# A change to a kernel

A Trainium2 kernel in Tile for eight cores. Each change is traced through the code before it is run; then its result is given, and at the end why.

## The inputs

From the reference program:

~~~python
D_MODEL = 1024
BATCH = 1
SEQ = 1024
DEPTH = 2
N_HEADS = D_MODEL // 128
QK_NOPE_DIM = 64
QK_ROPE_DIM = 32
QK_HEAD_DIM = QK_NOPE_DIM + QK_ROPE_DIM
V_HEAD_DIM = 64
ATTN_WIDTH = N_HEADS * V_HEAD_DIM
Q_LORA_RANK = D_MODEL // 4
KV_LORA_RANK = D_MODEL // 4
ROPE_THETA = 10000.0
Q_BLOCK = 128
FOURIER_WIDTH = D_MODEL // 2
FOURIER_GROUP_DIM = 128
N_FOURIER_GROUPS = FOURIER_WIDTH // FOURIER_GROUP_DIM
N_BRANCHES = 2
NORM_EPS = 1e-6
IN_WIDTH = (Q_LORA_RANK + KV_LORA_RANK + QK_ROPE_DIM + ATTN_WIDTH
            + 2 * FOURIER_WIDTH + N_BRANCHES * D_MODEL)
kernel_name = "hybrid_mla_fourier_gated_encoder"
_drawn_inputs = setup_float32
def setup_float32(seed: int = 0) -> dict:
    key = jax.random.key(0)
    ks = jax.random.split(key, 14)
    L, D = DEPTH, D_MODEL
    def nrm(k, shape, fan_in):
        return jax.random.normal(k, shape, jnp.float32) * fan_in ** -0.5
    def gain(k, shape):
        return 1.0 + 0.05 * jax.random.normal(k, shape, jnp.float32)
    return {
        "x": jax.random.normal(ks[0], (BATCH, SEQ, D), jnp.float32),
        "norm_g": gain(ks[1], (L, D)),
        "w_in": nrm(ks[2], (L, D, IN_WIDTH), D),
        "q_latent_g": gain(ks[3], (L, Q_LORA_RANK)),
        "kv_latent_g": gain(ks[4], (L, KV_LORA_RANK)),
        "w_uq": nrm(ks[5], (L, Q_LORA_RANK, N_HEADS * QK_HEAD_DIM), Q_LORA_RANK),
        "w_ukv": nrm(ks[6], (L, KV_LORA_RANK, N_HEADS * (QK_NOPE_DIM + V_HEAD_DIM)), KV_LORA_RANK),
        "q_head_g": gain(ks[7], (L, QK_HEAD_DIM)),
        "k_head_g": gain(ks[8], (L, QK_HEAD_DIM)),
        "w_attn_proj": nrm(ks[9], (L, ATTN_WIDTH, D), ATTN_WIDTH),
        "w_fourier_proj": nrm(ks[10], (L, FOURIER_WIDTH, D), FOURIER_WIDTH),
        "b_merge": 0.1 * jax.random.normal(ks[11], (L, N_BRANCHES, D), jnp.float32),
        "w_out": nrm(ks[12], (L, D, D), D) * (2 * DEPTH) ** -0.5,
    }
def setup_float32(seed=0):
    import zlib
    import numpy as np
    out = dict(_drawn_inputs(seed))
    spreads = {}
    factors = {'norm_g': 4.523,
     'q_latent_g': 8.0,
     'kv_latent_g': 8.0,
     'w_uq': 3.629,
     'w_ukv': 3.277,
     'q_head_g': 8.0,
     'k_head_g': 8.0,
     'w_attn_proj': 3.274,
     'b_merge': 8.0}
    for name, (base, spread) in spreads.items():
        noise = np.random.default_rng([zlib.crc32(name.encode()), seed]).standard_normal(out[name].shape)
        drawn = base * np.exp(spread * noise) if base else spread * noise
        out[name] = __import__('jax').numpy.asarray(drawn.astype(out[name].dtype))
    for name, factor in factors.items():
        out[name] = (out[name] * factor).astype(out[name].dtype)
    return out
def setup_inputs():
    return {k: jnp.asarray(v).astype(jnp.bfloat16) for k, v in setup_float32(0).items()}
~~~

## The kernel

This version passes the check below.

~~~python
from collections import deque
import numpy as np
from concourse import mybir
import concourse.bass as bass
BF = mybir.dt.bfloat16
F32 = mybir.dt.float32
F16 = mybir.dt.float16
FR = mybir.dt.float32r
AF = mybir.ActivationFunctionType
OP = mybir.AluOpType
AX = mybir.AxisListType
GROUPS = [list(range(8))]
EPS = 1e-6
QK_SCALE = 96.0 ** -0.5
def input_shard_spec():
    return {}
def _tables():
    n = np.arange(128)
    t1 = np.zeros((128, 8, 16, 2))
    for r in range(8):
        k2 = r + 8 * np.arange(16)
        a = 2 * np.pi * np.outer(n, k2) / 128
        t1[:, r, :, 0] = np.cos(a)
        t1[:, r, :, 1] = -np.sin(a)
    t1 = t1.reshape(128, 256) / np.sqrt(128)
    a = 2 * np.pi * np.outer(n, n) / 128
    c, s = np.cos(a) / np.sqrt(128), np.sin(a) / np.sqrt(128)
    t2 = np.concatenate([c, -s, s, c], axis=1)
    tw = np.zeros((8, 128, 2, 128))
    for pid in range(8):
        for j1 in range(8):
            for q in range(16):
                k = pid + 8 * q + 128 * np.arange(8)
                th = 2 * np.pi * j1 * k / 1024
                cols = q + 16 * np.arange(8)
                tw[pid, j1 * 16 + q, 0, cols] = np.cos(th)
                tw[pid, j1 * 16 + q, 1, cols] = np.sin(th)
    tw *= 0.5 / np.sqrt(8)
    inv = 10000.0 ** (-np.arange(16) / 16.0)
    cs = np.zeros((8, 128, 64))
    for pid in range(8):
        ang = ((8 * n + pid)[:, None] * inv[None]).astype(np.float64)
        cs[pid] = np.concatenate([np.cos(ang), np.cos(ang), np.sin(ang), np.sin(ang)], axis=1)
    eye = np.eye(128)
    t16 = np.concatenate([t1, t2], axis=1).astype(np.float16)
    e32 = eye.astype(np.float32)
    ctw = np.concatenate([cs.astype(np.float32), tw.reshape(8, 128, 256).astype(np.float16).view(np.float32)], axis=2)
    return t16, ctw, e32
def kernel(tc, ins, outs):
    nc = tc.nc
    T16, CTW, E32 = _tables()
    t16_d = nc.inline_tensor(T16, name="t16_c")
    ctw_d = nc.inline_tensor(CTW, name="ctw_c")
    e32_d = nc.inline_tensor(E32, name="e32_c")
    pid = nc.sync.partition_id()
    ACT, DVE, POOL, PE = nc.scalar, nc.vector, nc.gpsimd, nc.tensor
    with (
        tc.sbuf_pool(name="const", bufs=1) as cst,
        tc.sbuf_pool(name="wgt", bufs=2) as wp,
        tc.sbuf_pool(name="wg", bufs=8) as wgp,
        tc.sbuf_pool(name="act", bufs=1) as sb,
        tc.sbuf_pool(name="pt", bufs=4) as ptp,
        tc.psum_pool(name="ps", bufs=1) as pp,
    ):
        def psW(name, shape=(128, 512), dt=F32):
            return pp.tile(list(shape), dt, name=name, tag="W", bufs=2)
        def psS(name, shape=(128, 512), dt=F32):
            return pp.tile(list(shape), dt, name=name, tag="S", bufs=2)
        def psT(name, shape=(128, 512), dt=F32):
            return pp.tile(list(shape), dt, name=name, tag="T", bufs=2)
        def psO(name, shape=(128, 512), dt=F32):
            return pp.tile(list(shape), dt, name=name, tag="O", bufs=1)
        def psM(name, shape=(128, 512), dt=F32):
            return pp.tile(list(shape), dt, name=name, tag="M", bufs=1)
        ACT.preload_act_table_set("natural_log_exp_and_others")
        xrow = cst.tile([128, 1024], BF, name="xrow")
        x_own = ins["x"][0].rearrange("(r e) d -> e r d", e=8)[bass.ds(pid, 1)].rearrange("o r d -> (o r) d")
        for h in range(2):
            nc.sync.dma_start(out=xrow[:, 512 * h:512 * h + 512], in_=x_own[:, 512 * h:512 * h + 512])
        e32 = cst.tile([128, 128], F32, name="e32")
        ACT.dma_start(out=e32[:], in_=e32_d[:, :])
        vec = cst.tile([48, 128], BF, name="vec")
        ACT.dma_start(out=vec[0:16, :], in_=ins["norm_g"].rearrange("l (k p) -> (l k) p", p=128))
        ACT.dma_start(out=vec[16:48, :], in_=ins["b_merge"].rearrange("l b (k p) -> (l b k) p", p=128))
        vec2 = cst.tile([4, 96], BF, name="vec2")
        POOL.dma_start(out=vec2[0:2, :], in_=ins["q_head_g"][:, :])
        POOL.dma_start(out=vec2[2:4, :], in_=ins["k_head_g"][:, :])
        vec3 = cst.tile([4, 256], BF, name="vec3")
        POOL.dma_start(out=vec3[0:2, :], in_=ins["q_latent_g"][:, :])
        POOL.dma_start(out=vec3[2:4, :], in_=ins["kv_latent_g"][:, :])
        W = [{}, {}]
        gated = {}
        def gate(key, inst):
            info = mybir.DependencyInfo(mybir.DependencyClass.Sync, mybir.DependencyReason.DATA)
            for d in gated.pop(key, []):
                tc.add_manual_dep(d.ins, inst.ins.name, info, reason="weights after the exchange")
        def load_lat(l):
            w = W[l]["lat"] = wp.tile([128, 8, 544], BF, name="w_lat")
            src = ins["w_in"][l].rearrange("(k p) c -> p k c", p=128)
            for i in range(0, 8, 2):
                nc.sync.dma_start(out=w[:, i:i + 2, :], in_=src[:, i:i + 2, 0:544])
        def load_up(l):
            w = W[l]["ukv"] = wp.tile([128, 2, 1024], BF, name="w_ukv")
            src = ins["w_ukv"][l].rearrange("(k p) c -> p k c", p=128)
            for i in range(2):
                nc.sync.dma_start(out=w[:, i, :], in_=src[:, i, :])
            w = W[l]["uq"] = wp.tile([128, 2, 768], BF, name="w_uq")
            src = ins["w_uq"][l].rearrange("(k p) c -> p k c", p=128)
            for i in range(2):
                nc.sync.dma_start(out=w[:, i, :], in_=src[:, i, :])
        items = [(l, nm) for l in range(2) for nm in ("u", "zf", "za", "g0", "g1", "g2", "fp", "g3", "ap", "o0", "o1")]
        ring = {"next": 0, "free": 8}
        COL0 = {"u": 1056, "zf": 1568, "za": 544, "g0": 3104, "g1": 3616, "g2": 2080, "g3": 2592, "o0": 0, "o1": 512}
        HELD = {(0, "g1"): 0, (0, "g2"): 0, (0, "g3"): 0, (0, "fp"): 0, (1, "ap"): 1, (1, "o0"): 1, (1, "o1"): 1}
        def load_ring(l, nm):
            held = gated.setdefault(HELD[(l, nm)], []) if (l, nm) in HELD else []
            if nm in ("fp", "ap"):
                w = wgp.tile([128, 4, 1024], BF, name="w_" + nm, tag="g")
                src = ins["w_fourier_proj" if nm == "fp" else "w_attn_proj"][l].rearrange("(k p) c -> p k c", p=128)
                for i in range(4):
                    for j in range(2):
                        held.append(nc.sync.dma_start(out=w[:, i, 512 * j:512 * j + 512], in_=src[:, i, 512 * j:512 * j + 512]))
            else:
                w = wgp.tile([128, 8, 512], BF, name="w_" + nm, tag="g")
                src = ins["w_out" if nm[0] == "o" else "w_in"][l].rearrange("(k p) c -> p k c", p=128)
                c0 = COL0[nm]
                for i in range(8):
                    held.append(nc.sync.dma_start(out=w[:, i, :], in_=src[:, i, c0:c0 + 512]))
            W[l][nm] = w
        def refill(done=0):
            ring["free"] += done
            while ring["next"] < len(items) and ring["free"] > 0:
                if items[ring["next"]] == (1, "u"):
                    load_lat(1)
                    load_up(1)
                load_ring(*items[ring["next"]])
                ring["next"] += 1
                ring["free"] -= 1
        load_lat(0)
        load_up(0)
        ctw = cst.tile([128, 192], F32, name="ctw")
        nc.sync.dma_start(out=ctw[:], in_=ctw_d[bass.ds(pid, 1)].rearrange("o r d -> (o r) d"))
        cs = ctw[:, 0:64]
        tw = ctw[:, 64:192].bitcast(F16)
        t16 = cst.tile([128, 768], F16, name="t16")
        nc.sync.dma_start(out=t16[:], in_=t16_d[:, :])
        refill()
        T1 = t16[:, 0:256]
        T2re = t16[:, 256:512]
        T2im = t16[:, 512:768]
        idb = cst.tile([128, 128], BF, name="idb")
        DVE.tensor_copy(idb[:], e32[:])
        idr = cst.tile([128, 128], FR, name="idr")
        id2r = cst.tile([128, 128], FR, name="id2r")
        negi = cst.tile([128, 128], BF, name="negi")
        onesb = cst.tile([128, 2], BF, name="onesb")
        DVE.memset(onesb[:], 1.0)
        ones16 = cst.tile([128, 128], F16, name="ones16")
        POOL.memset(ones16[:], 1.0)
        epst = cst.tile([128, 1], F32, name="epst")
        POOL.memset(epst[:], EPS)
        nmp = cst.tile([128, 8, 128], BF, name="nmp")
        POOL.memset(nmp[:], 0.0)
        va = cst.tile([128, 8, 66], F16, name="va")
        POOL.memset(va[:, :, 64:66], 2.0)
        idh = cst.tile([128, 128], F16, name="idh")
        recvK = cst.tile([128, 8, 128], FR, name="recvK")
        recvQ = [cst.tile([128, 8, 64], FR, name="recvQ%d" % h) for h in range(2)]
        recvO = [cst.tile([64, 8, 64], F16, name="recvO%d" % h) for h in range(2)]
        recvFV = cst.tile([128, 8, 16, 12], F16, name="recvFV")
        POOL.tensor_copy(recvK[96:97, :, :], ones16[96:97, :].unsqueeze(1).broadcast_to([1, 8, 128]))
        warm = cst.tile([128, 512], BF, name="warm")
        DVE.memset(warm[:], 0.0)
        wm_ps = psO("wm_ps")
        for i in range(10):
            PE.matmul(wm_ps[:, :], warm[:, 0:128], warm[:], start=True, stop=True)
        vT = cst.tile([128, 48], F32, name="vT")
        hb = cst.tile([128, 32], F32, name="hb")
        xT = sb.tile([128, 8, 128], F32, name="xT", bufs=2)
        def keep_warm():
            PE.matmul(psT("wm_ps")[:, :], warm[:, 0:128], warm[:], start=True, stop=True)
        filler = deque()
        posts = deque()
        def fill(n=1):
            for _ in range(n):
                late = list(posts)
                posts.clear()
                if filler:
                    filler.popleft()()
                for f in late:
                    f()
        tabs = []
        gl = cst.tile([128, 2, 512], BF, name="gl")
        gh = cst.tile([128, 4, 32], BF, name="gh")
        def latent_gain(l, eng):
            g_ps = psW("gl_ps")
            for i in range(2):
                PE.matmul(g_ps[:, 256 * i:256 * i + 256], idb[0:4, 2 * i + l:2 * i + l + 1].broadcast_to([4, 128]), vec3[:, :], start=True, stop=True)
            eng(gl[:, l, :], g_ps[:, :])
        def head_tables():
            h_ps = psT("h_ps", (128, 1024), BF)
            PE.transpose(h_ps[0:96, 0:4], vec2[:, :], idb[0:4, 0:4])
            hg = cst.tile([96, 4], F32, name="hg")
            DVE.tensor_copy(hg[:], h_ps[0:96, 0:4])
            gqk = cst.tile([96, 2], F32, name="gqk")
            DVE.memset(gqk[64:96, :], 1.0)
            DVE.tensor_tensor(gqk[0:64, :], hg[0:64, 0:2], hg[0:64, 2:4], op=OP.mult)
            b_ps = psT("b_ps")
            for i in range(4):
                PE.matmul(b_ps[:, 32 * i:32 * i + 32], idb[0:4, i:i + 1].broadcast_to([4, 128]), vec2[:, 64:96], start=True, stop=True)
            DVE.tensor_copy(gh[:], b_ps[:, 0:128].rearrange("p (a c) -> p a c", c=32))
            for l in range(2):
                tq = cst.tile([128, 64], F32, name="tq_%d" % l)
                tk = cst.tile([128, 64], F32, name="tk_%d" % l)
                for i in range(2):
                    POOL.tensor_tensor(tk[:, 32 * i:32 * i + 32], cs[:, 32 * i:32 * i + 32], gh[:, 2 + l, :], op=OP.mult)
                    POOL.tensor_tensor(tq[:, 32 * i:32 * i + 32], cs[:, 32 * i:32 * i + 32], gh[:, l, :], op=OP.mult)
                tabs.append((gqk, tq, tk))
        with tc.manual_schedule(engines={mybir.EngineType.PE, mybir.EngineType.Activation, mybir.EngineType.DVE}):
            for l in range(2):
                w = W[l]
                gT = vT[:, 8 * l:8 * l + 8]
                hi = sb.tile([128, 8, 128], BF, name="hi")
                lo = sb.tile([128, 8, 128], BF, name="lo")
                sq = sb.tile([128, 8, 128], BF, name="sq")
                lat = psO("lat")
                kp = psM("kp")
                st = sb.tile([128, 16], F32, name="st", bufs=2)
                dg = sb.tile([128, 128], F16, name="dg")
                ms = psW("ms")
                def ms_mm(k):
                    PE.matmul(ms[:, 0:2], sq[:, k, :], onesb[:], start=k == 0, stop=k == 7)
                def lat_kv(k):
                    for part, src in enumerate((hi, lo)):
                        PE.matmul(kp[:, 0:288], src[:, k, :], w["lat"][:, k, 256:544], start=part == 0 and k == 0, stop=part == 1 and k == 7)
                def lat_ql(k):
                    for part, src in enumerate((hi, lo)):
                        PE.matmul(lat[:, 0:256], src[:, k, :], w["lat"][:, k, 0:256], start=part == 0 and k == 0, stop=part == 1 and k == 7)
                def x_hi(k, src):
                    ACT.activation(hi[:, k, :], src[:, k, :], AF.Copy, scale=gT[:, k:k + 1])
                def x_lo(k, src):
                    DVE.scalar_tensor_tensor(lo[:, k, :], src[:, k, :], gT[:, k:k + 1], hi[:, k, :], op0=OP.mult, op1=OP.subtract)
                if l == 0:
                    vT_ps = psT("vT_ps", (128, 1024), BF)
                    PE.transpose(vT_ps[:, 0:48], vec[:, :], idb[0:48, 0:48])
                    DVE.tensor_copy(vT[:], vT_ps[:, 0:48])
                    x_ps = [psS("x_ps", (128, 4, 128), BF) for h in range(2)]
                    for k in range(8):
                        PE.transpose(x_ps[k // 4][:, k % 4, :], xrow[:, 128 * k:128 * k + 128], idb[:])
                    def x_in(k):
                        DVE.tensor_copy(xT[:, k:k + 2, :], x_ps[k // 4][:, k % 4:k % 4 + 2, :])
                    x_in(0)
                    x_in(2)
                    for k in range(8):
                        x_hi(k, xT)
                        x_lo(k, xT)
                        if k in (0, 1):
                            x_in(4 + 2 * k)
                    for h in range(2):
                        POOL.tensor_tensor(sq[:, 4 * h:4 * h + 4, :], xT[:, 4 * h:4 * h + 4, :], xT[:, 4 * h:4 * h + 4, :], op=OP.mult)
                    for k in range(4):
                        lat_kv(k)
                        lat_ql(k)
                    latent_gain(0, ACT.copy)
                    head_tables()
                    DVE.tensor_scalar_mul(hb[:], vT[:, 16:48], 0.5)
                    DVE.tensor_copy(idr[:], e32[:])
                    DVE.tensor_scalar_mul(id2r[:], e32[:], 2.0)
                    DVE.tensor_scalar_mul(negi[:], e32[:], -1.0)
                    DVE.tensor_copy(idh[:], e32[:])
                    lat_kv(4)
                    lat_ql(4)
                    for k in range(5, 7):
                        lat_kv(k)
                        ms_mm(2 * k - 10)
                        ms_mm(2 * k - 9)
                    for k in range(4, 7):
                        ms_mm(k)
                    lat_ql(5)
                else:
                    xn = sb.tile([128, 8, 128], F32, name="xT", bufs=2)
                    x_ps2s = {}
                    def out_mm(k, i0, i1):
                        if i0 == 0:
                            x_ps2s[k] = psS("x_ps2")
                        c = k % 4
                        for i in range(i0, i1):
                            PE.matmul(x_ps2s[k][:, 0:128], W[0]["o%d" % (k // 4)][:, i, 128 * c:128 * c + 128], mT[:, i, :], start=i == 0, stop=i == 7)
                    for k in range(8 + 1):
                        if k < 8:
                            c = k % 4
                            if k == 0:
                                out_mm(0, 0, 6)
                                out_mm(1, 0, 6)
                                out_mm(0, 6, 8)
                            elif k == 1:
                                out_mm(1, 6, 8)
                            else:
                                out_mm(k, 0, 8)
                            x_ps2 = x_ps2s[k]
                            if c == 3:
                                refill(1)
                            DVE.scalar_tensor_tensor(xn[:, k, :], x_ps2[:, 0:128], 0.5, xT[:, k, :], op0=OP.mult, op1=OP.add)
                            x_hi(k, xn)
                            POOL.tensor_tensor(sq[:, k, :], xn[:, k, :], xn[:, k, :], op=OP.mult)
                        if k >= 1:
                            x_lo(k - 1, xn)
                        if k >= 2:
                            lat_kv(k - 2)
                            if k < 7:
                                lat_ql(k - 2)
                    xT = xn
                    lat_ql(5)
                    for k in range(7):
                        ms_mm(k)
                    lat_ql(6)
                lat_kv(7)
                ms_mm(7)
                if l == 0:
                    lat_ql(6)
                lat_ql(7)
                gqk, tq, tk = tabs[l]
                xg = sb.tile([128, 4, 128], F32, name="xg")
                for k in range(4):
                    POOL.tensor_tensor(xg[:, k, :], xT[:, 4 + k, :], gT[:, 4 + k:5 + k].broadcast_to([128, 128]), op=OP.mult)
                rb = sb.tile([128, 128], F32, name="rb")
                cg = sb.tile([128, 512], F32, name="cg")
                chi = sb.tile([128, 512], BF, name="chi")
                clo = sb.tile([128, 512], BF, name="clo")
                scr = sb.tile([128, 768], F32, name="scr")
                KV, QL = slice(256, 512), slice(0, 256)
                cT = sb.tile([128, 8, 128], BF, name="cT")
                def c_T(c_ps, s_, j):
                    src = (chi, clo)[j]
                    for i in range(2):
                        PE.transpose(c_ps[:, 2 * j + i, :], src[:, s_.start + 128 * i:s_.start + 128 * i + 128], idb[:])
                DVE.tensor_tensor(cg[:, KV], kp[:, 0:256], gl[:, l, KV], op=OP.mult)
                ACT.activation(st[:, 0:1], ms[:, 0:1], AF.Ln, scale=1.0 / 1024, bias=epst[:])
                ACT.activation(st[:, 1:2], st[:, 0:1], AF.Exp, scale=-0.5)
                ACT.copy(chi[:, KV], cg[:, KV])
                DVE.tensor_scalar_mul(dg[:], e32[:], st[:, 1:2])
                DVE.tensor_tensor(clo[:, KV], cg[:, KV], chi[:, KV], op=OP.subtract)
                DVE.tensor_tensor(cg[:, QL], lat[:, 0:256], gl[:, l, QL], op=OP.mult)
                ACT.activation(scr[:, 256:512], lat[:, 0:256], AF.Square, accum_out=st[:, 4:5])
                ACT.copy(chi[:, QL], cg[:, QL])
                c_kv = psT("c_kv", (128, 4, 128), BF)
                keep_warm()
                c_T(c_kv, KV, 0)
                rb_ps = psW("rb_ps")
                PE.matmul(rb_ps[:, 0:128], ones16[:], dg[:], start=True, stop=True)
                c_T(c_kv, KV, 1)
                DVE.tensor_copy(cT[:, 0:4, :], c_kv[:, :, :])
                ACT.copy(rb[:], rb_ps[:, 0:128])
                keep_warm()
                DVE.tensor_tensor(clo[:, QL], cg[:, QL], chi[:, QL], op=OP.subtract)
                c_ql = psW("c_ql", (128, 4, 128), BF)
                c_T(c_ql, QL, 0)
                DVE.tensor_scalar(st[:, 2:3], ms[:, 0:1], EPS / 1024, EPS * EPS, op0=OP.mult, op1=OP.add)
                hn = sb.tile([128, 8, 128], F16, name="hn")
                for k in range(4, 8):
                    POOL.tensor_tensor(hn[:, k, :], xg[:, k - 4, :], rb[:], op=OP.mult)
                ACT.activation(scr[:, 0:256], kp[:, 0:256], AF.Square, accum_out=st[:, 3:4])
                kpe = sb.tile([128, 32], F32, name="kpe")
                ACT.activation(kpe[:], kp[:, 256:288], AF.Copy, scale=st[:, 1:2])
                ACT.activation(st[:, 5:6], st[:, 3:4], AF.Ln, scale=1.0 / 256, bias=st[:, 2:3])
                ACT.activation(st[:, 6:7], st[:, 5:6], AF.Exp, scale=-0.5)
                ACT.activation(st[:, 7:8], st[:, 5:6], AF.Exp, scale=-1.0)
                sqp = sb.tile([128, 32], F32, name="sqp")
                ACT.activation(sqp[:], kpe[:], AF.Square, accum_out=st[:, 8:9])
                ukv = w["ukv"][:].rearrange("p k (h c) -> p k h c", c=128)
                k_ps = psT("k_ps")
                for i in range(4):
                    PE.matmul(k_ps[:, :], cT[:, i, :], ukv[:, i % 2, :, 0:64], start=i == 0, stop=i == 3)
                c_T(c_ql, QL, 1)
                DVE.tensor_copy(cT[:, 4:8, :], c_ql[:, :, :])
                v_ps = psO("v_ps")
                for i in range(4):
                    PE.matmul(v_ps[:, :], cT[:, i, :], ukv[:, i % 2, :, 64:128], start=i == 0, stop=i == 3)
                q_ps = [psS("q_ps0"), psS("q_ps1")]
                for b in range(2):
                    for i in range(4):
                        PE.matmul(q_ps[b][:, 0:384], cT[:, 4 + i, :], w["uq"][:, i % 2, 384 * b:384 * b + 384], start=i == 0, stop=i == 3)
                for k in range(4):
                    DVE.scalar_tensor_tensor(hn[:, k, :], xT[:, k, :], gT[:, k:k + 1], rb[:], op0=OP.mult, op1=OP.mult)
                POOL.tensor_scalar(st[:, 9:10], st[:, 4:5], 1.0 / 256, st[:, 2:3], op0=OP.mult, op1=OP.add)
                POOL.tensor_scalar_mul(st[:, 9:10], st[:, 9:10], EPS)
                kA = sb.tile([128, 32], F32, name="kA")
                kB = sb.tile([128, 32], F32, name="kB")
                POOL.tensor_tensor(kA[:], kpe[:], tk[:, 0:32], op=OP.mult)
                POOL.tensor_tensor(kB[:], kpe[:], tk[:, 32:64], op=OP.mult)
                POOL.tensor_tensor(kA[:, 0:16], kA[:, 0:16], kB[:, 16:32], op=OP.subtract)
                POOL.tensor_tensor(kA[:, 16:32], kA[:, 16:32], kB[:, 0:16], op=OP.add)
                ssh = sb.tile([128, 48], F32, name="ssh", bufs=2)
                sqk = sb.tile([128, 512], F32, name="sqk")
                qA = sb.tile([128, 8, 32], F32, name="qA")
                qB = sb.tile([128, 8, 32], F32, name="qB")
                qp = sb.tile([128, 8, 32], F32, name="qp")
                kn = [sb.tile([128, 4, 96], FR, name="kn%d" % b) for b in range(2)]
                qn = [sb.tile([128, 4, 96], FR, name="qn%d" % b) for b in range(2)]
                rk, rq, rkk = ssh[:, 24:32], ssh[:, 32:40], ssh[:, 40:48]
                qh_ = [q_ps[b][:, 0:384].rearrange("p (h c) -> p h c", c=96) for b in range(2)]
                def q_square(b):
                    ACT.activation(scr[:, 384 * b:384 * b + 384], q_ps[b][:, 0:384], AF.Square)
                    ACT.copy(qp[:, 4 * b:4 * b + 4, :], qh_[b][:, :, 64:96])
                    DVE.reduce_sum(ssh[:, 8 + 4 * b:12 + 4 * b], scr[:, 384 * b:384 * b + 384].rearrange("p (h c) -> p h c", c=96), axis=AX.X)
                    hs = slice(4 * b, 4 * b + 4)
                    POOL.tensor_tensor(qA[:, hs, :], qp[:, hs, :], tq[:, 0:32].unsqueeze(1).broadcast_to([128, 4, 32]), op=OP.mult)
                    POOL.tensor_tensor(qB[:, hs, :], qp[:, hs, :], tq[:, 32:64].unsqueeze(1).broadcast_to([128, 4, 32]), op=OP.mult)
                    POOL.tensor_tensor(qA[:, hs, 0:16], qA[:, hs, 0:16], qB[:, hs, 16:32], op=OP.subtract)
                    POOL.tensor_tensor(qA[:, hs, 16:32], qA[:, hs, 16:32], qB[:, hs, 0:16], op=OP.add)
                def q_rs(b):
                    c = slice(4 * b, 4 * b + 4)
                    ACT.activation(ssh[:, 16 + 4 * b:20 + 4 * b], ssh[:, 8 + 4 * b:12 + 4 * b], AF.Ln, scale=1.0 / 96, bias=st[:, 9:10])
                    ACT.activation(ssh[:, 32 + 4 * b:36 + 4 * b], ssh[:, 16 + 4 * b:20 + 4 * b], AF.Exp, scale=-0.5)
                def q_norm(b):
                    hs = slice(4 * b, 4 * b + 4)
                    DVE.tensor_tensor(qn[b][:, :, 0:64], qh_[b][:, :, 0:64], rq[:, hs].unsqueeze(2).broadcast_to([128, 4, 64]), op=OP.mult)
                    DVE.tensor_tensor(qn[b][:, :, 64:96], qA[:, hs, :], rq[:, hs].unsqueeze(2).broadcast_to([128, 4, 32]), op=OP.mult)
                ACT.activation(sqk[:], k_ps[:, :], AF.Square)
                DVE.reduce_sum(ssh[:, 0:8], sqk[:].rearrange("p (h c) -> p h c", c=64), axis=AX.X)
                DVE.tensor_scalar(ssh[:, 0:8], ssh[:, 0:8], st[:, 7:8], st[:, 8:9], op0=OP.mult, op1=OP.add)
                q_square(0)
                ACT.activation(ssh[:, 16:24], ssh[:, 0:8], AF.Ln, scale=1.0 / 96, bias=epst[:])
                ACT.activation(rk, ssh[:, 16:24], AF.Exp, scale=-0.5)
                DVE.tensor_scalar_mul(rkk, rk, st[:, 6:7])
                for b in range(2):
                    hs = slice(4 * b, 4 * b + 4)
                    DVE.tensor_tensor(
                        kn[b][:, :, 0:64], k_ps[:, 256 * b:256 * b + 256].rearrange("p (h c) -> p h c", c=64),
                        rkk[:, hs].unsqueeze(2).broadcast_to([128, 4, 64]), op=OP.mult)
                    DVE.tensor_tensor(
                        kn[b][:, :, 64:96], kA[:].unsqueeze(1).broadcast_to([128, 4, 32]),
                        rk[:, hs].unsqueeze(2).broadcast_to([128, 4, 32]), op=OP.mult)
                q_square(1)
                q_rs(0)
                q_norm(0)
                q_rs(1)
                q_norm(1)
                sendFV = sb.tile([128, 8, 16, 12], F16, name="sendFV")
                sendK = sb.tile([128, 8, 128], FR, name="sendK")
                sendQ = sb.tile([128, 2, 8, 64], FR, name="sendQ")
                us = sb.tile([128, 512], F16, name="us")
                u_ps = psW("u_ps")
                def u_mm(k0, k1):
                    for k in range(k0, k1):
                        PE.matmul(u_ps[:, :], hn[:, k, :], w["u"][:, k, :], start=k == 0, stop=k == 7)
                def zf_unit(c):
                    if c == 0:
                        zf_ps.append(psM("zf_ps"))
                    for k in range(8):
                        PE.matmul(zf_ps[0][:, 128 * c:128 * c + 128], w["zf"][:, k, 128 * c:128 * c + 128], hn[:, k, :], start=k == 0, stop=k == 7)
                zf_ps = []
                def head_T(src, b):
                    t_ps = psT("t_ps", (128, 4, 128), FR)
                    for i in range(4):
                        PE.transpose(t_ps[0:96, i, :], src[b][:, i, :], idr[:])
                    return t_ps[0:96, :, :].bitcast(F32)
                def four1(b):
                    a_ps = psW("a_ps")
                    for i in range(2):
                        PE.matmul(a_ps[:, 256 * i:256 * i + 256], us[:, 128 * (2 * b + i):128 * (2 * b + i) + 128], T1, start=True, stop=True)
                    (ACT.copy if b == 0 else DVE.tensor_copy)(
                        sendFV[:, :, :, 4 * b:4 * b + 4].rearrange("p r c (j i) -> p j r c i", j=2),
                        a_ps[:, :].rearrange("p (j r c i) -> p j r c i", j=2, r=8, i=2))
                zf_unit(0)
                u_mm(0, 2)
                t_ = head_T(kn, 0)
                ACT.copy(sendK[0:96, 0:4, :], t_)
                zf_unit(1)
                t_ = head_T(kn, 1)
                DVE.tensor_copy(sendK[0:96, 4:8, :], t_)
                with tc.collective(replica_groups=GROUPS, shared_outs=[recvK[:]], sems=1, stream="k") as cc:
                    (rv,) = cc.sems
                    inc = cc.remote_dma_broadcast_einops(recvK[0:96], sendK[0:96], remote_sem=rv, rearrange="R p S f -> S p R f")
                    cc.wait_inc(rv, inc, acquire=[recvK[0:96]])
                u_mm(2, 8)
                sq_out = [sendQ[0:96, :, 4 * b:4 * b + 4, :].rearrange("p t h r -> p h t r") for b in range(2)]
                t_ = head_T(qn, 0)
                ACT.activation(sq_out[0], t_.rearrange("p h (t r) -> p h t r", t=2), AF.Copy, scale=gqk[:, l:l + 1])
                ACT.copy(us[:], u_ps[:, :])
                zf_unit(2)
                t_ = head_T(qn, 1)
                DVE.tensor_scalar_mul(sq_out[1], t_.rearrange("p h (t r) -> p h t r", t=2), gqk[:, l:l + 1])
                for h in range(2):
                    with tc.collective(replica_groups=GROUPS, shared_outs=[recvQ[h][:]], sems=1, stream="q%d" % h) as cc:
                        (rv,) = cc.sems
                        inc = cc.remote_dma_broadcast_einops(recvQ[h][0:96], sendQ[0:96, h], remote_sem=rv, rearrange="R p S f -> S p R f")
                        cc.wait_inc(rv, inc, acquire=[recvQ[h][0:96]])
                zf_unit(3)
                ACT.activation(sendFV[:, :, :, 8:12], v_ps[:, :].rearrange("p (h c i) -> p h c i", c=16, i=4), AF.Copy, scale=st[:, 6:7])
                four1(0)
                four1(1)
                with tc.collective(replica_groups=GROUPS, shared_outs=[recvFV[:]], sems=1, stream="fv") as cc:
                    (rv,) = cc.sems
                    inc = cc.remote_dma_broadcast_einops(
                        recvFV[:].rearrange("p s c i -> p s (c i)"), sendFV[:].rearrange("p s c i -> p s (c i)"),
                        remote_sem=rv, rearrange="R p S f -> S p R f")
                    cc.wait_inc(rv, inc, acquire=[recvFV[:]])
                refill(1)
                zs = {nm: sb.tile([128, 4, 128], F16, name="zs_" + nm) for nm in ("zf", "za")}
                tg = [sb.tile([128, 512], F16, name="tg%d" % j) for j in range(4)]
                mf = sb.tile([128, 2, 512], F16, name="mf")
                fz = sb.tile([128, 4, 128], F16, name="fz")
                gs = sb.tile([128, 4, 256], F16, name="gs")
                cur = {}
                def z_unit(nm, c, l=l, w=w, hn=hn, zs=zs, cur=cur):
                    if c == 0:
                        cur["z"] = psW("z_ps")
                    z_ps = cur["z"]
                    for k in range(8):
                        PE.matmul(z_ps[:, 128 * c:128 * c + 128], w[nm][:, k, 128 * c:128 * c + 128], hn[:, k, :], start=k == 0, stop=k == 7)
                    if c == 3:
                        refill(1)
                        tz = sb.tile([128, 512], F16, name="tz", bufs=2)
                        ACT.activation(tz[:], z_ps[:, :], AF.Tanh, scale=0.5)
                        posts.append(lambda: DVE.scalar_tensor_tensor(zs[nm][:].rearrange("p c r -> p (c r)"), tz[:], 1.0, z_ps[:, :], op0=OP.add, op1=OP.mult))
                def g_unit(j, c, l=l, w=w, hn=hn, tg=tg, cur=cur):
                    if c % 2 == 0:
                        cur["g"] = psW("gp")
                    gp = cur["g"]
                    for k in range(8):
                        PE.matmul(gp[:, 128 * (c % 2):128 * (c % 2) + 128], w["g%d" % j][:, k, 128 * c:128 * c + 128], hn[:, k, :], start=k == 0, stop=k == 7)
                    if c % 2 == 1:
                        for i in range(2):
                            bi = 16 * l + (8, 12, 0, 4)[j] + c - 1 + i
                            ACT.activation(tg[j][:, 128 * (c - 1 + i):128 * (c + i)], gp[:, 128 * i:128 * i + 128], AF.Tanh, scale=0.5, bias=hb[:, bi:bi + 1])
                    if c == 3:
                        refill(1)
                def f2_unit(b, gs=gs):
                    g_ps = psW("g_ps")
                    for i in range(2):
                        for ri, tab in ((0, T2re), (1, T2im)):
                            PE.matmul(g_ps[:, 256 * i:256 * i + 256], recvFV[:].rearrange("p s c i -> p (s c) i")[:, :, 2 * (2 * b + i) + ri], tab,
                                      start=ri == 0, stop=ri == 1)
                    posts.append(lambda: DVE.tensor_copy(gs[:, 2 * b:2 * b + 2, :], g_ps[:, :].rearrange("p (g c) -> p g c", g=2)))
                def f3_unit(gs=gs, fz=fz, zs=zs):
                    f_ps = psW("f_ps")
                    for g_ in range(4):
                        for ri in range(2):
                            PE.matmul(f_ps[:, 128 * g_:128 * g_ + 128], gs[:, g_, 128 * ri:128 * ri + 128], tw[:, 128 * ri:128 * ri + 128], start=ri == 0, stop=ri == 1)
                    posts.append(lambda: DVE.tensor_tensor(fz[:].rearrange("p c r -> p (c r)"), f_ps[:, :], zs["zf"][:].rearrange("p c r -> p (c r)"), op=OP.mult))
                def y_unit(j, c2, w=w, fz=fz, tg=tg, mf=mf, cur=cur):
                    if c2 == 0:
                        cur["y"] = psW("yf_ps")
                    y_ps = cur["y"]
                    for c in (2 * c2, 2 * c2 + 1):
                        for k in range(4):
                            PE.matmul(y_ps[:, 128 * c:128 * c + 128], w["fp"][:, k, 512 * j + 128 * c:512 * j + 128 * c + 128], fz[:, k, :], start=k == 0, stop=k == 3)
                    if c2 == 1:
                        if j == 1:
                            refill(1)
                        posts.append(lambda: DVE.scalar_tensor_tensor(mf[:, j, :], tg[j][:], 1.0, y_ps[:, :], op0=OP.add, op1=OP.mult))
                tz = sb.tile([128, 512], F16, name="tz", bufs=2)
                gate(l, ACT.activation(tz[:], zf_ps[0][:, :], AF.Tanh, scale=0.5))
                DVE.scalar_tensor_tensor(zs["zf"][:].rearrange("p c r -> p (c r)"), tz[:], 1.0, zf_ps[0][:, :], op0=OP.add, op1=OP.mult)
                refill(1)
                for c in range(4):
                    filler.append(lambda c=c, f=z_unit: f("za", c))
                for j in range(2):
                    for c in range(4):
                        filler.append(lambda j=j, c=c, f=g_unit: f(j, c))
                if l == 0:
                    filler.append(lambda: latent_gain(1, ACT.copy))
                for b in range(2):
                    filler.append(lambda b=b, f=f2_unit: f(b))
                for c in range(4):
                    filler.append(lambda j=2, c=c, f=g_unit: f(j, c))
                    if c == 1:
                        filler.append(f3_unit)
                for j in range(2):
                    for c2 in range(2):
                        filler.append(lambda j=j, c=c2, f=y_unit: f(j, c))
                for c in range(4):
                    filler.append(lambda j=3, c=c, f=g_unit: f(j, c))
                fill(6)
                POOL.tensor_copy(va[:, :, 0:64].rearrange("p s (c i) -> p s c i", i=4), recvFV[:, :, :, 8:12])
                mx = sb.tile([128, 8, 2], F32, name="mx", bufs=2)
                sendO = sb.tile([64, 2, 8, 64], F16, name="sendO")
                def pass1(t, hf):
                    s_ps = psS("s_ps")
                    q_t = recvQ[t // 4][0:96, 2 * (t % 4):2 * (t % 4) + 2, :]
                    PE.matmul(s_ps[:, :], q_t, recvK[0:96, 4 * hf:4 * hf + 4, :], start=True, stop=True)
                    DVE.reduce_max(mx[:, t, hf:hf + 1], s_ps[:, :], axis=AX.X)
                def rowmax(qd):
                    ts_ = slice(2 * qd, 2 * qd + 2)
                    DVE.tensor_reduce(nmp[:, ts_, 96:97], mx[:, ts_, :], axis=AX.X, op=OP.max)
                def maxrow(qd):
                    m_ps = psM("m_ps")
                    for i in range(2):
                        PE.matmul(m_ps[:, 128 * i:128 * i + 128], nmp[:, 2 * qd + i, :], negi[:], start=True, stop=True)
                    c0 = 4 * (qd % 2)
                    ACT.copy(recvQ[qd // 2][96:97, c0:c0 + 4, :], m_ps[96:97, 0:256].rearrange("p (t r) -> p t r", t=4))
                pts, o_tiles = {}, {}
                def scores(n):
                    qd, p = n // 4, n % 4
                    c0 = 4 * (qd % 2)
                    st_ps = psT("st_ps")
                    for i in range(2):
                        PE.matmul(st_ps[:, 256 * i:256 * i + 256], recvK[0:97, 2 * p + i, :], recvQ[qd // 2][0:97, c0:c0 + 4, :], start=True, stop=True)
                    pts[n] = ptp.tile([128, 512], F16, name="pt")
                    ACT.activation(pts[n][:], st_ps[:, :], AF.Exp, scale=QK_SCALE)
                def pv(n):
                    qd, p = n // 4, n % 4
                    if p == 0:
                        o_tiles[qd] = psO("o_ps")
                    o_ps = o_tiles[qd]
                    for i in range(2):
                        kt = 2 * p + i
                        for t in range(2):
                            PE.matmul(
                                o_ps[:, 128 * t:128 * t + 66], pts[n][:, 256 * i + 128 * t:256 * i + 128 * t + 128], va[:, kt, :],
                                start=kt == 0 and t == 0, stop=kt == 7, skip_group_check=True)
                    if p == 3:
                        ov = o_ps[:, 0:256].rearrange("p (t c) -> p t c", t=2)
                        rec = sb.tile([128, 2], F32, name="rec", bufs=2)
                        DVE.reciprocal(rec[:], ov[:, :, 64])
                        on = sb.tile([128, 2, 64], F16, name="on", bufs=2)
                        DVE.tensor_tensor(on[:], ov[:, :, 0:64], rec[:].unsqueeze(2).broadcast_to([128, 2, 64]), op=OP.mult)
                        o_tiles[qd] = on
                def out_T(qd):
                    oT_ps = psM("oT_ps", (64, 256), F16)
                    for t in range(2):
                        PE.transpose(oT_ps[:, 128 * t:128 * t + 128], o_tiles[qd][:, t, :], idh[:])
                    c0 = 4 * (qd % 2)
                    DVE.tensor_copy(sendO[:, qd // 2, c0:c0 + 4, :], oT_ps[:, :].rearrange("p (t r) -> p t r", t=4))
                    if qd % 2 == 1:
                        h = qd // 2
                        with tc.collective(replica_groups=GROUPS, shared_outs=[recvO[h][:]], sems=1, stream="o%d" % h) as cc:
                            (rv,) = cc.sems
                            inc = cc.remote_dma_broadcast_einops(recvO[h][:], sendO[:, h], remote_sem=rv, rearrange="R p S f -> S p R f")
                            cc.wait_inc(rv, inc, acquire=[recvO[h][:]])
                for n in range(4):
                    pass1(n // 2, n % 2)
                    if n >= 1:
                        fill(1)
                rowmax(0)
                pass1(2, 0)
                fill(1)
                maxrow(0)
                pass1(2, 1)
                fill(1)
                for n in range(16):
                    scores(n)
                    if n < 10:
                        pass1((n + 6) // 2, n % 2)
                        if n % 4 == 1:
                            rowmax(1 + n // 4)
                    fill({0: 1, 2: 1, 6: 2, 10: 2, 13: 1, 14: 1}.get(n, 0))
                    if n >= 2:
                        pv(n - 2)
                    if n % 4 == 2 and n < 12:
                        maxrow(1 + n // 4)
                    if n % 4 == 3 and n >= 7:
                        out_T(n // 4 - 1)
                pv(14)
                fill(1)
                pv(15)
                fill(1)
                out_T(3)
                if l == 1:
                    xr = sb.tile([128, 8, 128], FR, name="xr", tag="sendK")
                    POOL.tensor_copy(xr[:], xT[:])
                    f_out = []
                    for p in range(4):
                        f_out.append((psT if p < 2 else psS)("f_out"))
                        for c in range(2):
                            PE.matmul(f_out[p][:, 128 * c:128 * c + 128], xr[:, 2 * p + c, :], id2r[:], start=c == 0, stop=False, skip_group_check=True)
                oz = sb.tile([128, 4, 128], F16, name="oz")
                def gate_o(h):
                    ro = recvO[h][:].rearrange("p (a b) r -> p a b r", b=2)
                    for b in range(2):
                        DVE.tensor_tensor(oz[64 * b:64 * b + 64, :, 64 * h:64 * h + 64], ro[:, :, b, :], zs["za"][64 * b:64 * b + 64, :, 64 * h:64 * h + 64], op=OP.mult)
                gate_o(0)
                fill(len(filler) + 1)
                if l == 0:
                    ACT.preload_act_table_set("natural_log_exp_and_others")
                gate_o(1)
                mT = sb.tile([128, 8, 128], F16, name="mT")
                for p in range(4):
                    j, c2 = p // 2, p % 2
                    y_ps = psW("ya_ps")
                    for c in range(2):
                        for k in range(4):
                            PE.matmul(y_ps[:, 128 * c:128 * c + 128], w["ap"][:, k, 256 * p + 128 * c:256 * p + 128 * c + 128], oz[:, k, :], start=k == 0, stop=k == 3)
                    if p == 3:
                        refill(1)
                    ma = sb.tile([128, 256], F16, name="ma", bufs=2)
                    for c in range(2 if p == 3 else 1):
                        n_ = 128 if p == 3 else 256
                        a_, s_ = slice(n_ * c, n_ * c + n_), slice(256 * c2 + n_ * c, 256 * c2 + n_ * c + n_)
                        DVE.scalar_tensor_tensor(ma[:, a_], tg[2 + j][:, s_], 1.0, y_ps[:, a_], op0=OP.add, op1=OP.mult)
                        (DVE if p == 3 else POOL).tensor_tensor(
                            mT[:, 2 * p:2 * p + 2, :].rearrange("p c r -> p (c r)")[:, a_], ma[:, a_], mf[:, j, s_], op=OP.add)
                if l == 1:
                    def out_piece(p, k0, k1):
                        for k in range(k0, k1):
                            PE.matmul(f_out[p][:, 0:256], mT[:, k, :], w["o%d" % (p // 2)][:, k, 256 * (p % 2):256 * (p % 2) + 256], start=False, stop=k == 7, skip_group_check=True)
                    out_piece(0, 0, 6)
                    for p in range(4):
                        out_piece(p, 6 if p == 0 else 0, 8)
                        so = sb.tile([128, 256], BF, name="so", bufs=4)
                        ACT.activation(so[:], f_out[p][:, 0:256], AF.Copy, scale=0.5)
                        ga = wgp.tile([128, 8, 256], BF, name="ga", tag="g")
                        with tc.collective(replica_groups=GROUPS, shared_outs=[ga[:]], sems=1, stream="f%d" % p) as cc:
                            (rv,) = cc.sems
                            inc = cc.remote_dma_broadcast_einops(ga[:], so[:], remote_sem=rv, repeat="R p f -> S p R f")
                            cc.wait_inc(rv, inc, acquire=[ga[:]])
                        nc.sync.dma_start(
                            out=outs[0][0].rearrange("(r e) d -> r e d", e=8)[:, :, 256 * p:256 * p + 256], in_=ga[:])
~~~

## The check

Each version is built for the chip and then run in the instruction-level simulator with its race detector on. The run must end, and the outputs must be finite and agree with the reference within bounds. A version can fail by a data race, a semaphore race, a deadlock, NaN or inf, wrong values, a read of memory that it has not written, or a refusal by the build. The simulator fills memory that was never written with NaN and refuses most reads of bytes that still belong to an earlier tile. Tile gives a tile its slot at its first write; tiles of one tag take their slots in the order in which the code first writes them, while other ready work may be reordered; a deadlock over slots is found when the kernel is built.

## Change 1, to the kernel above

~~~diff
--- before.py
+++ after.py
@@ -95,19 +95,21 @@
             for d in gated.pop(key, []):
                 tc.add_manual_dep(d.ins, inst.ins.name, info, reason="weights after the exchange")
         def load_lat(l):
+            held = gated.setdefault(2, []) if l == 1 else []
             w = W[l]["lat"] = wp.tile([128, 8, 544], BF, name="w_lat")
             src = ins["w_in"][l].rearrange("(k p) c -> p k c", p=128)
             for i in range(0, 8, 2):
-                nc.sync.dma_start(out=w[:, i:i + 2, :], in_=src[:, i:i + 2, 0:544])
+                held.append(nc.sync.dma_start(out=w[:, i:i + 2, :], in_=src[:, i:i + 2, 0:544]))
         def load_up(l):
+            held = gated.setdefault(2, []) if l == 1 else []
             w = W[l]["ukv"] = wp.tile([128, 2, 1024], BF, name="w_ukv")
             src = ins["w_ukv"][l].rearrange("(k p) c -> p k c", p=128)
             for i in range(2):
-                nc.sync.dma_start(out=w[:, i, :], in_=src[:, i, :])
+                held.append(nc.sync.dma_start(out=w[:, i, :], in_=src[:, i, :]))
             w = W[l]["uq"] = wp.tile([128, 2, 768], BF, name="w_uq")
             src = ins["w_uq"][l].rearrange("(k p) c -> p k c", p=128)
             for i in range(2):
-                nc.sync.dma_start(out=w[:, i, :], in_=src[:, i, :])
+                held.append(nc.sync.dma_start(out=w[:, i, :], in_=src[:, i, :]))
         items = [(l, nm) for l in range(2) for nm in ("u", "zf", "za", "g0", "g1", "g2", "fp", "g3", "ap", "o0", "o1")]
         ring = {"next": 0, "free": 8}
         COL0 = {"u": 1056, "zf": 1568, "za": 544, "g0": 3104, "g1": 3616, "g2": 2080, "g3": 2592, "o0": 0, "o1": 512}
@@ -341,8 +343,8 @@
                 DVE.tensor_scalar_mul(dg[:], e32[:], st[:, 1:2])
                 DVE.tensor_tensor(clo[:, KV], cg[:, KV], chi[:, KV], op=OP.subtract)
                 DVE.tensor_tensor(cg[:, QL], lat[:, 0:256], gl[:, l, QL], op=OP.mult)
+                ACT.copy(chi[:, QL], cg[:, QL])
                 ACT.activation(scr[:, 256:512], lat[:, 0:256], AF.Square, accum_out=st[:, 4:5])
-                ACT.copy(chi[:, QL], cg[:, QL])
                 c_kv = psT("c_kv", (128, 4, 128), BF)
                 keep_warm()
                 c_T(c_kv, KV, 0)
@@ -354,7 +356,6 @@
                 keep_warm()
                 DVE.tensor_tensor(clo[:, QL], cg[:, QL], chi[:, QL], op=OP.subtract)
                 c_ql = psW("c_ql", (128, 4, 128), BF)
-                c_T(c_ql, QL, 0)
                 DVE.tensor_scalar(st[:, 2:3], ms[:, 0:1], EPS / 1024, EPS * EPS, op0=OP.mult, op1=OP.add)
                 hn = sb.tile([128, 8, 128], F16, name="hn")
                 for k in range(4, 8):
@@ -371,6 +372,9 @@
                 k_ps = psT("k_ps")
                 for i in range(4):
                     PE.matmul(k_ps[:, :], cT[:, i, :], ukv[:, i % 2, :, 0:64], start=i == 0, stop=i == 3)
+                for k in range(4):
+                    DVE.scalar_tensor_tensor(hn[:, k, :], xT[:, k, :], gT[:, k:k + 1], rb[:], op0=OP.mult, op1=OP.mult)
+                c_T(c_ql, QL, 0)
                 c_T(c_ql, QL, 1)
                 DVE.tensor_copy(cT[:, 4:8, :], c_ql[:, :, :])
                 v_ps = psO("v_ps")
@@ -380,8 +384,6 @@
                 for b in range(2):
                     for i in range(4):
                         PE.matmul(q_ps[b][:, 0:384], cT[:, 4 + i, :], w["uq"][:, i % 2, 384 * b:384 * b + 384], start=i == 0, stop=i == 3)
-                for k in range(4):
-                    DVE.scalar_tensor_tensor(hn[:, k, :], xT[:, k, :], gT[:, k:k + 1], rb[:], op0=OP.mult, op1=OP.mult)
                 POOL.tensor_scalar(st[:, 9:10], st[:, 4:5], 1.0 / 256, st[:, 2:3], op0=OP.mult, op1=OP.add)
                 POOL.tensor_scalar_mul(st[:, 9:10], st[:, 9:10], EPS)
                 kA = sb.tile([128, 32], F32, name="kA")
@@ -556,17 +558,14 @@
                 refill(1)
                 for c in range(4):
                     filler.append(lambda c=c, f=z_unit: f("za", c))
-                for j in range(2):
+                for j in range(3):
                     for c in range(4):
                         filler.append(lambda j=j, c=c, f=g_unit: f(j, c))
                 if l == 0:
                     filler.append(lambda: latent_gain(1, ACT.copy))
                 for b in range(2):
                     filler.append(lambda b=b, f=f2_unit: f(b))
-                for c in range(4):
-                    filler.append(lambda j=2, c=c, f=g_unit: f(j, c))
-                    if c == 1:
-                        filler.append(f3_unit)
+                filler.append(f3_unit)
                 for j in range(2):
                     for c2 in range(2):
                         filler.append(lambda j=j, c=c2, f=y_unit: f(j, c))
@@ -615,8 +614,10 @@
                         rec = sb.tile([128, 2], F32, name="rec", bufs=2)
                         DVE.reciprocal(rec[:], ov[:, :, 64])
                         on = sb.tile([128, 2, 64], F16, name="on", bufs=2)
-                        DVE.tensor_tensor(on[:], ov[:, :, 0:64], rec[:].unsqueeze(2).broadcast_to([128, 2, 64]), op=OP.mult)
+                        on_i = DVE.tensor_tensor(on[:], ov[:, :, 0:64], rec[:].unsqueeze(2).broadcast_to([128, 2, 64]), op=OP.mult)
                         o_tiles[qd] = on
+                        if l == 0 and qd == 1:
+                            gate(2, on_i)
                 def out_T(qd):
                     oT_ps = psM("oT_ps", (64, 256), F16)
                     for t in range(2):
~~~

### Trace

**Step 1, the hunks in order.**
- `load_lat` and `load_up`: for l = 1 the eight weight DMAs (4 + 2 + 2) are appended to `gated[2]`. Tags `w_lat`, `w_ukv`, `w_uq` of pool `wp`.
- `ACT.copy(chi[:, QL], ...)` goes ahead of the Square that writes `scr[:, 256:512]` and `st[:, 4:5]`.
- `c_T(c_ql, QL, 0)` moves from before the k matmuls to after them. PSUM tag W.
- The four DVE writes of `hn[:, 0:4]` move from after the q matmuls to before the copy into `cT[:, 4:8]`.
- Filler: the `g2` units join the j loop, so `f3_unit` directly follows the two `f2_unit` entries. Buffers `gs`, `fz`, tag W, deque `posts`.
- `pv`: the result of the `on` multiply is kept, and `gate(2, on_i)` runs at l = 0, qd = 1.

**Step 2, is the gate called after the held loads exist?** `gated.pop(key, [])` sees only DMAs already traced. The first `refill()` loads items 0 to 7. The `refill(1)` after the fv collective loads item 8 (`ap`), the one after the zf Tanh loads item 9 (`o0`), and `z_unit` at c = 3 loads item 10 (`o1`). `g_unit(0, 3)` then reaches item 11, `(1, "u")`, which calls `load_lat(1)` and `load_up(1)`. That unit is filler index 7. `fill(6)` takes indices 0 to 5, and the pass1 loop takes 6, 7 and 8 at n = 1, 2, 3. The gate comes at `pv(7)`, in trip n = 9 of the scores loop, so all eight DMAs are in the list.

**Step 3, can the gated DMAs close a cycle?** `on_i` needs `o_ps` of qd = 1, thus `pts`, `va`, `recvK` and `recvQ`, none of them derived from layer 1's latent weights. The first readers of those weights are layer 1's `lat_kv` and the later k, v and q matmuls, traced after `on_i`. For slots, each `wp` name has two buffers, and l = 1 takes the second, so no earlier tile must be released. The (1, "u") ring tile has tag "g", so its first write is not ordered behind these tags. Key 2 collides with neither `HELD` value 0 nor 1, and `gate(l, ...)` never pops it. The step yields later loads only.

**Step 4, the ACT swap.** `chi[:, QL]` is read by the DVE subtract into `clo[:, QL]`, and `st[:, 4:5]` by the POOL `tensor_scalar`; both remain later in the code. The copy reads `cg[:, QL]`, written by the DVE multiply just above. Nothing reads a value before its write here.

**Step 5, `c_ql` in tag W.** From `ms` on, the tag's first writes are `ms`, `rb_ps`, `c_ql`, in the same order as before. With two slots `c_ql` needs that of `ms` or that of `rb_ps`; the last readers of `ms`, the Ln and `DVE.tensor_scalar(st[:, 2:3], ms[:, 0:1], ...)`, and that of `rb_ps`, `ACT.copy(rb[:], rb_ps[:, 0:128])`, are all traced before the moved transposes. Part 0 writes pieces 0 and 1, and part 1 writes 2 and 3, all before the copy into `cT[:, 4:8, :]`. `chi[:, QL]` and `clo[:, QL]` are ready earlier. The next W tile is `u_ps`, much later. No wait points backwards.

**Step 6, the `hn` writes.** They read `xT`, `gT` and `rb`; `rb` is written by `ACT.copy(rb[:], rb_ps[:, 0:128])` above. The first reader of `hn` is `zf_unit(0)`, still later. On DVE they now sit between the `st[:, 2:3]` op and the `cT` copy, and wait on nothing PE produces afterwards. In layer 1 the old `hn` readers are `zf_unit`, `u_mm` and filler units of layer 0, all traced earlier, the last of them drained by `fill(len(filler) + 1)`. This closes on the printed order.

**Step 7, the filler order.** New indices at l = 0: za 0–3, g0 4–7, g1 8–11, g2 12–15, `latent_gain` 16, f2(0) 17, f2(1) 18, f3 19, y 20–23, g3 24–27. After index 8 the two single fills take 9 and 10; in the loop n = 0 takes 11, n = 2 takes 12, n = 6 takes 13 and 14, n = 10 takes 15 and 16, n = 13 takes 17, n = 14 takes 18. The fill after `pv(14)` takes 19.

Ring release order is still g0, g1, g2, fp, g3, matching the load order.

**Step 8, is `gs` complete when `f3_unit` reads it?** The writer is deferred: `posts.append(lambda: DVE.tensor_copy(gs[:, 2 * b:2 * b + 2, :], ...))`. `fill` does `late = list(posts)`, `posts.clear()`, then `filler.popleft()()`, and only then `for f in late: f()`. By hand:
- Index 17: f2(0) writes its `g_ps`; posts = [copy0].
- Index 18: late = [copy0]; f2(1) runs and appends copy1; then copy0 writes `gs[:, 0:2, :]`.
- Index 19: late = [copy1]; `f3_unit` runs and issues matmuls for `g_` = 0, 1, 2, 3, with `gs[:, g_, 128 * ri:128 * ri + 128]` as stationary operand; only then does copy1 write `gs[:, 2:4, :]`.

So the matmuls for `g_` = 2 and 3 are traced before the only writer of that half. In the version before, `g_unit(2, 0)` and `g_unit(2, 1)` stood between f2(1) and f3, and the first of them flushed copy1. That spacing is gone.

**Step 9, can the tracking repair the order?** Dependencies follow the traced accesses, so copy1 is a write after f3's read: it waits for the matmuls rather than feeding them. PE and DVE are under `manual_schedule`, in any case. No race arises, since the pair is ordered, only in the wrong direction. No deadlock arises either: f3's `f_ps` needs the slot of f2(0), released by copy0, which is already traced.

**Step 10, what do those bytes hold?** `gs` is its own name in pool `sb` with bufs = 1, allocated once per layer. In layer 0 nothing has written columns 2 and 3, so the matmul reads memory never written, which the simulator fills with NaN. If the run went on, the NaN would enter `f_ps`, `fz`, `yf_ps` and `mf`. Layer 1 has the same succession (f2 at 16 and 17, f3 at 18) and would read bytes left by the earlier tile.

**Step 11, remaining places.** The y units follow f3: y(0, 0) at index 20 reads `fz` before the post that writes it, because f3's post also runs after the popped unit. In the version before, `g_unit(2, 2)` separated f3 from the first y unit. Hence a second early read, of all of `fz`, by the y matmuls `fz[:, k, :]`, again certain and slightly later.

**Step 12, weighing.** The gate, the ACT swap, `c_ql` and `hn` close. The filler move gives two reads ahead of their writers, on every schedule. The first met is f3 on `gs[:, 2:4, :]` in layer 0, a read of unwritten memory; NaN downstream is the nearest alternative label. The forecast is a failure by that read.

Verdict before the run: it reads memory that it has not written, or goes out of bounds (chance of passing: 3 in 100).

### Result

The version read memory that it had not written, or went out of bounds.

~~~text
concourse.bass_interp.WorkerFailure: Worker process crashed during simulation: 1 (exit code 1), 2 (exit code 1), 3 (exit code 1), 4 (exit code 1), 5 (exit code 1), 6 (exit code 1), 7 (exit code 1), 8 (exit code 1)
Worker 1 raised RuntimeError: Attempt to read data for sbuf tensor gs_620 (id: 91) accessed memory that's uninitialized
(The other workers' errors are in this exception's `raised`, and on stderr.)
~~~

## Trying a fix

Steps 8 and 10 found it: `gs_620` is layer 0's `gs`, and all eight workers read its half `gs[:, 2:4, :]` before copy1. Step 11's early read of `fz` is the same slip. Each read needs one filler unit ahead of it; g3 units keep g2 grouped.

~~~diff
--- before.py
+++ after.py
@@ -566,9 +566,12 @@
                 for b in range(2):
                     filler.append(lambda b=b, f=f2_unit: f(b))
-                filler.append(f3_unit)
+                for c in range(2):
+                    filler.append(lambda j=3, c=c, f=g_unit: f(j, c))
+                    if c == 0:
+                        filler.append(f3_unit)
                 for j in range(2):
                     for c2 in range(2):
                         filler.append(lambda j=j, c=c2, f=y_unit: f(j, c))
-                for c in range(4):
+                for c in range(2, 4):
                     filler.append(lambda j=3, c=c, f=g_unit: f(j, c))
                 fill(6)
~~~

`g_unit(3, 0)` flushes copy1 before `f3_unit`, and `g_unit(3, 1)` flushes the write of `fz` before the first y unit. The risk is tag W: `gp` stays open across `f_ps`, but copy1 frees the second slot and the Tanh frees the first before `yf_ps`. The g3 weights are already loaded in both layers, 28 units remain in layer 0, and fp is still released before g3. A fault hidden in the gated loads remains possible. Chance of passing: 90 in 100.

The patched version passed the check.

The run confirms that one g3 unit ahead of each reader suffices in the simulator; the version was not run on a chip. The patch cures both reads, and no run tested its halves apart. It keeps g2 grouped but splits g3 around the y units; by the code, the old g2 split would also do, giving up that grouping; it was not run with the rest of change 1. That all eight workers read the half `gs[:, 2:4, :]` too early follows from the code, which is the same for all of them: the message gives a tensor for Worker 1 alone, and names no half.

## Why change 1 failed

The rule comes from the body of `fill`: a deferred write runs after the next popped unit, so the reader must not be that unit. Before the change, `g_unit(2, 0)` and `g_unit(2, 1)` protected `gs`, and `g_unit(2, 2)` protected `fz`.

A chip would be harmed too (not run): the code gives the copy no place before the matmuls, so half of `gs` would be whatever SBUF held.

The trace in hindsight. The forecast of the failure was right. Steps 8 and 10 decided it, and both hold: running `fill` by hand over filler indices 17, 18 and 19 puts copy1 after f3's matmuls.

The message settles the choice in steps 10 and 12 between an unwritten read and later NaN. It leaves step 11's early read of `fz` unreached; by the code that is a real second fault, and the patched version lacks it because `g_unit(3, 1)` separates f3 from the y units. The pass also shows that the gate, the ACT swap and the moved `c_ql` and `hn` lines, which the repair leaves alone, pass the check as part of the patched version.

To carry over. When entries of a work queue with deferred writes are reordered, run the queue by hand and check that each posted write is issued before the unit that reads it. With this `fill`, while the queue holds units, that takes at least one other unit between the two.
